# A change to a kernel

A Trainium2 kernel in Tile. Each change is traced through the code before it is run; then its result is given, and at the end why.

## The inputs

From the reference program:

~~~python
D_MODEL = 1024
BATCH = 1
SEQ = 2048
DEPTH = 1
DEC_BATCH = 8
DEC_SEQ = 4
PAST_LEN = 16384
PAGE_SIZE = 128
POOL_WIDTH = D_MODEL // 2
POOL_WINDOWS = (2, 4, 8, 16)
POOL_GROUPS = len(POOL_WINDOWS)
POOL_GROUP_DIM = POOL_WIDTH // POOL_GROUPS
POOL_HIST = max(POOL_WINDOWS) - 1
SSM_WIDTH = D_MODEL // 2
SSM_GROUP_DIM = 16
SSM_GROUPS = SSM_WIDTH // SSM_GROUP_DIM
SSM_STATE = 64
DT_MIN = 0.001
DT_MAX = 0.1
N_BRANCHES = 2
IN_WIDTH = POOL_WIDTH + SSM_WIDTH + N_BRANCHES * D_MODEL
D_FF = -(-8 * D_MODEL // (3 * 256)) * 256
RMS_EPS = 1e-6
kernel_name = 'hybrid_pool_s5_gated_decoder_step'
~~~

The reference program's inputs, by name, type and shape:

~~~text
x_prompt: float32 [1, 2048, 1024]
x_sample: float32 [8, 4, 1024]
state_pool: float32 [1, 8, 15, 512]
state_ssm_re: float32 [1, 8, 32, 64]
state_ssm_im: float32 [1, 8, 32, 64]
norm_mix: float32 [1, 1024]
w_in: float32 [1, 1024, 3072]
pool_w: float32 [1, 4, 128, 128]
pool_scale: float32 [1, 512]
ssm_a_re: float32 [1, 32, 64]
ssm_a_im: float32 [1, 32, 64]
ssm_log_dt: float32 [1, 32]
ssm_b_re: float32 [1, 32, 64, 16]
ssm_b_im: float32 [1, 32, 64, 16]
ssm_c_re: float32 [1, 32, 16, 64]
ssm_c_im: float32 [1, 32, 16, 64]
ssm_d: float32 [1, 512]
glu_w: float32 [1, 512, 512]
glu_b: float32 [1, 512]
w_branch_pool: float32 [1, 512, 1024]
w_branch_ssm: float32 [1, 512, 1024]
w_out: float32 [1, 1024, 1024]
norm_ffn: float32 [1, 1024]
ffn_w_gate: float32 [1, 1024, 2816]
ffn_w_up: float32 [1, 1024, 2816]
ffn_w_down: float32 [1, 2816, 1024]
norm_final: float32 [1024]
~~~

## The kernel

This version passes the check below. Parts that the changes do not touch are left out, as marked.

~~~python
from contextlib import ExitStack
from functools import partial
import concourse.bass as bass
import concourse.tile as tile
from concourse import mybir
from concourse._compat import with_exitstack
from concourse.masks import make_identity
F32 = mybir.dt.float32
F16 = mybir.dt.float16
BF16 = mybir.dt.bfloat16
I32 = mybir.dt.int32
AF = mybir.ActivationFunctionType
OP = mybir.AluOpType
# ... lines 14 to 20 left out
NT = NP_ + NS
D = 1024
KB = D // 128
# ... lines 24 to 27 left out
SUBC = [(i * 256, 256) for i in range(7)] + [(1792, 288)]
XR = [(0, 256), (256, 256), (512, 256), (768, 272)]
BLK = [(i * 128, 128) for i in range(16)] + [(2048, 32)]
class Env:
    pass
def pow2(E, b, n=1, tag="pw", lo=1e-30, hi=1e30):
# ... lines 34 to 40 left out
def split(E, hi, lo, x, s):
    E.nc.scalar.activation(hi, x, AF.Copy, scale=s)
    E.nc.vector.scalar_tensor_tensor(lo, x, s, hi, op0=OP.mult, op1=OP.subtract)
def rstd_of(E, ss, n, w=128):
# ... lines 45 to 51 left out
    for _ in range(3):
# ... lines 53 to 58 left out
        nc.vector.scalar_tensor_tensor(y, a, 1.5, y, op0=OP.add, op1=OP.mult)
    return y
def absmax(E, x, n=1, out=None):
    nc = E.nc
    m = E.small.tile([128, 2], F32, tag="am", name="am")
    nc.vector.tensor_reduce(m[:, 0:1], x, axis=AX.X, op=OP.max, apply_absolute_value=True)
    nc.gpsimd.partition_all_reduce(m[:, 1:2], m[:, 0:1], 128, RMAX)
    return m[:, 1:2]
def pow2_root(E, x, junk, ps, f):
# ... lines 68 to 78 stand in the diff
        nc.tensor.matmul(p[:, 256:257], E.ones, m[:1, 1:2], start=True, stop=True)
        top = p[:, 256:257]
    yield
    nc.vector.tensor_scalar(m[:, 2:3], top, 1e-36, 1e36, op0=OP.max, op1=OP.min)
    nc.vector.tensor_scalar(m[:, 3:4].bitcast(I32), m[:, 2:3].bitcast(I32), 1, None, op0=OP.logical_shift_right)
    nc.vector.tensor_scalar(m[:, 4:5].bitcast(I32), m[:, 3:4].bitcast(I32), 127 << 22, None, op0=OP.add)
    yield pow2(E, m[:, 4:5], 1, "pz")
def bcast_row(E, pool, t, n, name, bufs=None):
    r = pool.tile([128, n], F32, name=name, bufs=bufs)
    E.nc.sync.dma_start(r, bass.AP(tensor=t.tensor, offset=t.offset, ap=[[0, 128], [1, n]]))
    return r
def mm3(nc, q, ah, al, bh, bl, first, last):
    nc.tensor.matmul(q, ah, bh, start=first, stop=False)
    nc.tensor.matmul(q, ah, bl, start=False, stop=False)
    nc.tensor.matmul(q, al, bh, start=False, stop=last)
# ... lines 94 to 99 left out
def put_part(E, ps, eng, part, w, dst, n0, tag):
# ... lines 101 to 103 left out
    eng(dst[:, :, n0:n0 + w], p[:, :, :w])
class Win:
    def __init__(self, E, ctx, w_in, g):
        self.E, self.w = E, w_in
# ... lines 108 to 112 left out
        self.raw = ctx.enter_context(E.tc.tile_pool(name="wraw", bufs=2))
        self.wp = ctx.enter_context(E.tc.tile_pool(name="wpart", bufs=3))
        self.R, self.W = {}, {}
    def load(self, c, half=None):
        if c not in self.R:
            self.R[c] = self.raw.tile([128, KB, 256], F32, name="wr")
        n = slice(0, 256) if half is None else slice(half * 128, half * 128 + 128)
        w = self.w[:, c * 256:(c + 1) * 256].rearrange("(k p) f -> p k f", p=128)
        self.E.nc.sync.dma_start(self.R[c][:, :, n], w[:, :, n])
    def prep(self, c, ps=None, half=None):
        E, nc, t = self.E, self.E.nc, self.R[c]
        if c not in self.W:
            self.W[c] = [self.wp.tile([128, KB, 256], F16, name="w" + v) for v in "hl"] + [[None, None]]
# ... lines 126 to 134 stand in the diff
        nc.vector.tensor_scalar(cc[:, 0:1], inv, 1.0 / SX, None, op0=OP.mult)
        nc.vector.tensor_scalar(cc[:, 1:2], inv, 0.5 / SX, None, op0=OP.mult)
        for i in range(2):
            if half is None or half == i:
                cs[i] = cc
        for k in range(KB):
            if k % 4 == 0:
                yield
            split(E, wh[:, k, n], wl[:, k, n], t[:, k, n], gs[:, k:k + 1])
        yield
    def mm(self, ps, c, cb, xh, xl, n0, w):
        wh, wl, cc = self.W[c]
        q = ps.tile([128, 512], F32, name="mm", tag="mm", bufs=4)
        f, n = slice(cb * 128, cb * 128 + 128), slice(n0, n0 + w)
        for k in range(KB):
            mm3(self.E.nc, q[:, :w], wh[:, k, f], wl[:, k, f], xh[:, k, n], xl[:, k, n], k == 0, k == KB - 1)
        return q, cc[cb]
def norm_in(E, ps, win, x_p, x_s, xh, xl, u_d, s5):
    nc, tc = E.nc, E.tc
    with ExitStack() as ctx:
        ld = ctx.enter_context(tc.tile_pool(name="xld", bufs=5))
        wk = ctx.enter_context(tc.tile_pool(name="xwk", bufs=2))
        X = {}
# ... lines 158 to 166 left out
        win.load(2, 0)
        win.load(2, 1)
        load(1)
        load(2)
        win.load(3)
        load(3)
        def norm(bs):
            w = BLK[bs[0]][1]
            ss = E.small.tile([128, len(bs)], F32, tag=f"ss{len(bs)}", name="ss")
            for i, b in enumerate(bs):
# ... lines 177 to 183 left out
            for i, b in enumerate(bs):
                hi, lo = norm_parts(E, wk, X.pop(b), w, rs[:w, i:i + 1])
                n0 = BLK[b][0]
                T[b] = [partial(put_part, E, ps, nc.scalar.copy, hi, w, xh, n0, "tp"),
                        partial(put_part, E, ps, nc.vector.tensor_copy, lo, w, xl, n0, "s5")]
                yield
        nl = [4]
        T = {}
        def loads_to(b):
            while nl[0] <= min(b, 16):
                load(nl[0])
                nl[0] += 1
        def put(b):
            for f in T.pop(b):
                f()
# ... lines 199 to 210 stand in the diff
        step(w)
        step(g)
        step(w)
        step(g)
# ... lines 215 to 246 stand in the diff
                s5.loads()
            if p == 3:
                win.load(0)
            if p == 5:
                win.load(1)
            if p == 6:
                wp = win.prep(0)
            f = [f for b in nb for f in T.pop(b)] if p else []
# ... lines 255 to 281 stand in the diff
            q, cc = win.mm(ps, c, cb, xh, xl, n0, w)
            o = wk.tile([128, 512], F32, name="go", bufs=3)
            if c < 2:
                dst = u_d[512 + c * 256 + cb * 128:640 + c * 256 + cb * 128]
                nc.scalar.activation(o[:, :w], q[:, :w], AF.Copy, scale=cc[:, 0:1])
# ... lines 287 to 293 stand in the diff
HD = 16
SP = 64
NC = NP_ // L
UC = NC + 16
YC = NC + 8
def tt(E, o, a, b, op):
    E.nc.vector.tensor_tensor(o, a, b, op=op)
def exp_f32(E, pool, x, n, tag):
    nc = E.nc
# ... lines 303 to 317 left out
def sincos_f32(E, pool, x, n):
# ... lines 319 to 341 left out
    for i, (f, o) in enumerate(((s, c), (c, s))):
# ... lines 343 to 355 left out
class S5:
    def __init__(self, E, ctx, ps, w, u_d, y_d, outs):
        self.E, self.ctx, self.ps, self.w, self.u_d, self.y_d, self.outs = E, ctx, ps, w, u_d, y_d, outs
    def loads(self):
        E, nc, w = self.E, self.E.nc, self.w
        K = self.ctx.enter_context(E.tc.tile_pool(name="s5k", bufs=1, side="right", reuse_waits="tile"))
        self.K = K
        n = NG + NG // 2
        P = K.tile([128, 2, L + 1, n], F32, name="pw5")
# ... lines 365 to 367 left out
        BT = K.tile([128, 2, NG, HD], F32, name="bt")
        CT = K.tile([128, 2, NG, HD], F32, name="ct")
        self.dv = dv = K.tile([128, NG], F32, name="dv")
        PV = K.tile([128, 2, L, NG], F32, name="pv5")
# ... lines 372 to 381 left out
        for i, nm in enumerate(("ssm_a_re", "ssm_a_im")):
# ... lines 383 to 387 left out
        BA = s.tile([128, NG, HD], F32, name="ba")
        BB = s.tile([128, NG, HD], F32, name="bb")
# ... lines 390 to 392 left out
        for i, nm in enumerate(("ssm_c_re", "ssm_c_im")):
# ... lines 394 to 397 left out
        for i, nm in enumerate(("state_ssm_re", "state_ssm_im")):
# ... lines 399 to 401 left out
        nc.sync.dma_start(dv[112:128], w["ssm_d"].rearrange("o (g h) -> h (o g)", h=HD))
        self.L = ld, an, BA, BB, bn, cn, sn
    def bload(self, v):
        bn = self.l.tile([NG, 2, SP * HD], F32, name="bn")
        for i, nm in enumerate(("ssm_b_re", "ssm_b_im")):
            self.E.nc.sync.dma_start(bn[:, (i + v) % 2], self.w[nm].rearrange("o g p h -> (o g) (p h)"))
        return bn
    def btr(self, bn, dst):
        p = self.ps.tile([128, 512], F32, name="mm", tag="s5", bufs=2)
        src = bn.rearrange("g r (p h) -> g h (r p)", h=HD)
        for h in range(HD):
            self.E.nc.tensor.transpose(p[:, h * NG:(h + 1) * NG], src[:, h], self.E.id32[:NG, :NG])
        self.E.nc.vector.tensor_copy(dst.rearrange("p g h -> p h g"), p.rearrange("p (h g) -> p h g", g=NG))
    def setup(self):
        E, nc, w, ps = self.E, self.E.nc, self.w, self.ps
        n = NG + NG // 2
        P, EL, S0, S0P, BT, CT, PV = self.P, self.EL, self.S0, self.S0P, self.BT, self.CT, self.PV
        ld, an, BA, BB, bn, cn, sn = self.L
        with self.lx, E.tc.tile_pool(name="s5s", bufs=1, side="right", reuse_waits="tile") as s:
# ... lines 421 to 467 left out
            for j in range(L):
                nc.vector.tensor_copy(PV[:, :, j], P[:, :, L - 1 - j, :NG])
                if j % 4 == 3:
                    yield
            nc.vector.tensor_copy(EL[:, 0:2, 0], P[:, :, L, NG:])
# ... lines 473 to 485 left out
            tb = s.tile([128, NG, HD], F32, name="tb")
            crb = cr[:, :, None].to_broadcast([128, NG, HD])
            cib = ci[:, :, None].to_broadcast([128, NG, HD])
            for i, (x, y, op) in enumerate(((BA, BB, OP.add), (BB, BA, OP.subtract))):
# ... lines 490 to 509 left out
    def pools(self):
        E = self.E
        self.mats = self.ctx.enter_context(E.tc.tile_pool(name="s5m", bufs=1, side="right", reuse_waits="tile"))
        self.wk = self.ctx.enter_context(E.tc.tile_pool(name="s5w", bufs=1, side="right", reuse_waits="tile"))
        self.M = {}
    def outer(self, o, p, b):
        nc = self.E.nc
        t5 = self.mats.tile([128, 8, L, HD], F32, name="t5")
        for i, x in ((0, o), (1, t5)):
            nc.vector.tensor_tensor(x.rearrange("p g j h -> p j g h"), p[:, i][:, :, :, None].to_broadcast([128, L, 8, HD]),
                                    b[:, i][:, None].to_broadcast([128, L, 8, HD]), op=OP.mult)
        f = "p g j h -> p (g j h)"
        nc.vector.tensor_tensor(o.rearrange(f), o.rearrange(f), t5.rearrange(f), op=OP.add)
    def vmat(self, un):
        E, nc, ps, mp = self.E, self.E.nc, self.ps, self.mats
        G = slice(un * 8, un * 8 + 8)
        VT = mp.tile([128, 8, L, HD], F32, name="vt", tag="vt")
        self.outer(VT, self.PV[:, :, :, G], self.BT[:, :, G])
        yield 2 if un < 3 else 1
        V = mp.tile([128, 8, 128], F32, name="v5")
        for h in range(2):
            p = ps.tile([128, 512], F32, name="mm", tag="s5", bufs=2)
            for g in range(4):
                nc.tensor.transpose(p[:, g * 128:(g + 1) * 128], VT[:, h * 4 + g].rearrange("p j h -> p (j h)"), E.id32)
            nc.scalar.copy(V[:, h * 4:h * 4 + 4].rearrange("p g m -> p (g m)"), p)
        p = ps.tile([128, 512], F32, name="mm", tag="s5", bufs=2)
        for g in range(8):
            nc.tensor.matmul(p[:, g * HD:(g + 1) * HD], VT[:, g].rearrange("p j h -> p (j h)"),
                             self.CT[:, 0, un * 8 + g], start=True, stop=True)
        M = mp.tile([128, 8, HD], F32, name="m5")
        nc.scalar.copy(M.rearrange("p g h -> p (g h)"), p[:, :128])
        dd = mp.tile([128, 8, HD], F32, name="dd")
        hi = slice(96, 128)
# ... lines 543 to 558 stand in the diff
        self.outer(O, self.P[:, :, 1:, G], self.CT[:, :, G])
        self.M[un] = (T, O)
        yield 0
    def load(self, un):
        E, nc = self.E, self.E.nc
        U = self.wk.tile([128, 8, UC], F32, name="u5", bufs=2)
        self.U[un] = U
        o = self.u_d.offset + un * 128 * NT
        src = lambda c, n: bass.AP(tensor=self.u_d.tensor, offset=o + c, ap=[[NT, HD], [HD * NT, 8], [1, n]])
        nc.gpsimd.memset(U[64:128, :, NC:NC + 8], 0.0)
        nc.gpsimd.memset(U[0:64, :, NC + 8:], 0.0)
        for j in range(L):
            nc.sync.dma_start(U[HD * j:HD * j + HD, :, 0:NC], src(j * NC, NC))
            if j < 4:
                nc.sync.dma_start(U[HD * j:HD * j + HD, :, NC:NC + 8], src(NP_ + 8 * j, 8))
                nc.sync.dma_start(U[64 + HD * j:64 + HD * j + HD, :, NC + 8:], src(NP_ + 8 * j, 8))
    def states(self, un):
        E, nc, ps, wk = self.E, self.E.nc, self.ps, self.wk
        V, U = self.M[un][0], self.U[un]
        R = [wk.tile([128, 4, UC], F32, name=f"r{i}") for i in range(2)]
        for g in range(8):
            p = ps.tile([128, 512], F32, name="mm", tag="s5", bufs=2)
# ... lines 581 to 587 stand in the diff
        for r in range(4):
            er, ei, en = (self.EL[:, v, k, un * 4 + r:un * 4 + r + 1] for v in range(3))
            for i in range(2):
                nc.vector.scalar_tensor_tensor(o[i][:, r], x[i][:, r], er, a[i][:, r], op0=OP.mult, op1=OP.add)
            for i, e2 in ((0, en), (1, ei)):
                nc.vector.scalar_tensor_tensor(o[i][:, r], x[1 - i][:, r], e2, o[i][:, r], op0=OP.mult, op1=OP.add)
    def scan(self, un, R):
        E, nc, wk = self.E, self.E.nc, self.wk
        pr = slice(un * 4, un * 4 + 4)
# ... lines 597 to 599 left out
        for i, (x, y, op) in enumerate(((s0r, s0i, OP.subtract), (s0i, s0r, OP.add))):
# ... lines 601 to 603 left out
            tt(E, self.fin[:, i, 1:, pr], q[:, 2], R[i][:, :, NC + 8:].rearrange("p r b -> p b r"), OP.add)
        sl = lambda a, b, st: [R[i][:, :, a:b:st] for i in range(2)]
# ... lines 606 to 630 left out
    def outputs(self, un, a):
        E, nc, ps, wk = self.E, self.E.nc, self.ps, self.wk
        pr = slice(un * 4, un * 4 + 4)
        T, O = self.M.pop(un)
        U = self.U.pop(un)
        S = wk.tile([128, 8, YC], F32, name="st5")
        nc.gpsimd.memset(S[:, :, 0:1], 0.0)
        nc.scalar.copy(S[:, :, NC:], self.S0[:, un * 8:un * 8 + 8])
        for i in range(2):
# ... lines 640 to 646 stand in the diff
            nc.tensor.matmul(p[:, :YC], T[:, g].rearrange("p t h -> p (t h)"), U[:, g, :YC], start=True, stop=False)
            nc.tensor.matmul(p[:, :YC], O[:, g].rearrange("p t h -> p (t h)"), S[:, g], start=False, stop=True)
            nc.scalar.copy(Y[:, g], p[:, :YC])
            if g % 4 == 3:
                yield
        nc.vector.tensor_reduce(self.ymx[:, un:un + 1], Y.rearrange("p g c -> p (g c)"), axis=AX.X, op=OP.max,
                                apply_absolute_value=True)
        o = self.y_d.offset + un * 128 * NT
        dst = lambda c, n: bass.AP(tensor=self.y_d.tensor, offset=o + c, ap=[[NT, HD], [HD * NT, 8], [1, n]])
        for t in range(L):
            nc.sync.dma_start(dst(t * NC, NC), Y[HD * t:HD * t + HD, :, 0:NC])
            if t < 4:
                nc.sync.dma_start(dst(NP_ + 8 * t, 8), Y[HD * t:HD * t + HD, :, NC:])
        yield
    def finish(self):
        E, nc, ps, wk = self.E, self.E.nc, self.ps, self.wk
# ... lines 663 to 667 left out
        nc.scalar.copy(o[:, :256], p[:, :256])
        nc.scalar.copy(o[:16, 256:], p[:16, 256:])
# ... lines 670 to 676 left out
    def run(self):
# ... lines 678 to 680 left out
        for un in range(4):
            R = self.states(un)
# ... lines 683 to 687 left out
            yield from self.scan(un, R)
            yield from self.outputs(un, R)
# ... lines 690 to 694 left out
class FFN:
    P = {1: (0, 0), 2: (1, 1), 3: (6, 2), 4: (2, 3), 5: (3, 4), 6: (4, 5), 7: (5, 6)}
    def __init__(self, E, ctx, cf, f_d, fs, inv_hn, kf, wg, wu, wd):
        self.E, self.f_d, self.fs, self.inv_hn, self.kf = E, f_d, fs, inv_hn, kf
        self.wg, self.wu, self.wd = wg, wu, wd
        self.raw = ctx.enter_context(E.tc.tile_pool(name="fraw", bufs=1, side="right", reuse_waits="tile"))
# ... lines 701 to 703 left out
        self.R, self.W, self.C = {}, {}, {}
# ... lines 705 to 707 left out
    def load(self, i):
# ... lines 709 to 711 left out
        for nm, w in (("gr", self.wg), ("ur", self.wu)):
            r = self.raw.tile([128, KB, 128], F32, name=nm)
            nc.sync.dma_start(r, w[:, c].rearrange("(k p) f -> p k f", p=128))
            t.append(r)
        self.R[i] = t
# ... lines 717 to 720 left out
    def stat(self, i, d):
        E, nc = self.E, self.E.nc
        m = E.small.tile([128, 6], F32, tag="fm", name="fm")
        for j, t in enumerate((*(t.rearrange("p k f -> p (k f)") for t in self.R[i]), d)):
# ... lines 725 to 734 left out
        s, inv = pow2(E, b, 4, "pf", 2.0 ** -48, 1e18)
# ... lines 736 to 738 left out
        tt(E, c[:, 2:3], s[:, 0:1], inv[:, 1:2], OP.mult)
        nc.vector.tensor_scalar(c[:, 3:4], c[:, 2:3], -1.0, None, op0=OP.mult)
        nc.vector.tensor_scalar(c[:, 6:8], inv[:, 0:2], self.inv_hn, 4.0, op0=OP.mult, op1=OP.mult)
# ... lines 742 to 745 left out
        E, nc = self.E, self.E.nc
# ... lines 747 to 752 left out
    def prep(self, i):
        E, nc, c = self.E, self.E.nc, self.C[i]
        g, u = self.R.pop(i)
        f = "p k f -> p (k f)"
        a11, a12, a21, a22 = (t[:, k:k + 4].rearrange(f) for t in (g, u) for k in (0, 4))
        W = self.wp.tile([128, 2, 7, 512], F16, name="W")
        self.W[i] = W
        S = [self.cmb().rearrange("p (j n) -> p j n", j=2) for j in range(2)]
        s1, s2, s3, s4 = (t[:, j] for t in S for j in range(2))
        src = {0: (slice(0, 2), g.rearrange(f), c[:, 0:1]), 3: (slice(3, 5), S[0].rearrange(f), c[:, 1:2]),
               5: (slice(5, 7), S[1].rearrange(f), c[:, 1:2]), 2: (slice(2, 3), a22, c[:, 1:2])}
        def hi(k):
            o, x, s = src[k]
            nc.scalar.activation(W[:, 0, o].rearrange(f), x, AF.Copy, scale=s)
        def lo(k):
            o, x, s = src[k]
            o = [W[:, v, o].rearrange(f) for v in range(2)]
            nc.vector.scalar_tensor_tensor(o[1], x, s, o[0], op0=OP.mult, op1=OP.subtract)
        hi(0)
        tt(E, s1, a21, a22, OP.add)
        nc.vector.scalar_tensor_tensor(s2, a11, c[:, 3:4], s1, op0=OP.mult, op1=OP.add)
        yield
        hi(3)
        lo(0)
        yield
        nc.vector.scalar_tensor_tensor(s3, a11, c[:, 2:3], a21, op0=OP.mult, op1=OP.subtract)
        nc.vector.scalar_tensor_tensor(s4, a12, c[:, 2:3], s2, op0=OP.mult, op1=OP.subtract)
        hi(2)
        yield
        lo(2)
        hi(5)
        if i + 1 < NF:
            self.load(i + 1)
        yield
        lo(3)
        yield
        lo(5)
    def work(self, i):
        yield from self.prep(i + 1)
# ... lines 792 to 800 left out
    def tick(self):
        if self.bg is not None:
            next(self.bg, None)
    def part(self, i, r, first):
        E, nc, tmp = self.E, self.E.nc, self.tmp
# ... lines 806 to 809 left out
        bank = lambda: (self.px.tile([128, 512], F32, name="pa", bufs=2) if first else
                        self.ps.tile([128, 512], F32, name="p", bufs=6))[:, :w]
        def mm(q, p, begin, end):
            a, b = self.P[p]
            for k in range(4):
                ka = slice(k * 128, k * 128 + 128)
                for v, (x, y) in enumerate(((0, 0), (0, 1), (1, 0))):
                    nc.tensor.matmul(q, W[:, x, a, ka], X[b][:, y, k, :w], start=begin and k == v == 0,
                                     stop=end and k == 3 and v == 2, skip_group_check=True)
        def gate(g, nm):
            t = T(nm)
            nc.scalar.activation(t, g, AF.Tanh, scale=c[:, 4:5])
            nc.scalar.activation(t, t, AF.Identity, scale=c[:, 5:6], bias=c[:, 5:6])
# ... lines 823 to 833 left out
        nc.scalar.copy(p1, x)
        y = bank()
        mm(y, 5, True, False)
        nc.scalar.copy(p5, y)
        self.tick()
        mm(x, 6, False, False)
        nc.scalar.copy(u, x)
# ... lines 841 to 844 left out
        nc.scalar.copy(v, x)
# ... lines 846 to 857 left out
    def flush(self, i, g):
        s, j = divmod(i, 2 * NJ) if i < 2 * NJ else (1, i - 2 * NJ)
        self.E.nc.sync.dma_start(self.f_d[s][4 * g:4 * g + 4, :, j].rearrange("b p h n -> p b h n"), self.F[i % 2][g])
    def up(self, ctx, cf, X, F):
        E, nc = self.E, self.E.nc
# ... lines 863 to 866 left out
        for _ in self.prep(0):
            pass
        X[0] = []
        for j, src in enumerate(self.x_d):
            t = xp.tile([128, 2, 4, 256], F16, name=f"x0{j}")
            nc.sync.dma_start(t, src)
            X[0].append(t)
        self.tm2 = pool(cf, "ftm2", 2)
        self.ps = pool(cf, "fps", 2, space=PSUM)
        n = NF - 2
        with E.tc.manual_schedule(engines=IN_ORDER):
            for i in range(n):
                self.bg = self.work(i)
                for j, r in enumerate((1, 2, 3, 0)):
                    self.part(i, r, i == 0 and r in (1, 2))
                    if j == 2:
                        self.flush(i, 1)
                for _ in self.bg:
                    pass
                self.flush(i, 0)
        self.bg = None
        for j, (i, r) in enumerate(((n, 1), (n, 2), (n + 1, 2), (n + 1, 1), (n, 3), (n, 0), (n + 1, 3), (n + 1, 0))):
# ... lines 889 to 891 left out
            if j == 0:
                for _ in self.bg:
                    pass
                self.begin()
            if j > 3:
                self.flush(i, r // 2)
# ... lines 898 to 908 left out
        E, nc = self.E, self.E.nc
# ... lines 910 to 919 left out
    def wload(self, j):
        nc = self.E.nc
        t = []
        for c, nm in enumerate(("gr", "ur")):
# ... lines 924 to 926 left out
            t.append(r)
        self.R[j] = t
    def piece(self, j, w):
        return self.B[j][0] if w == 0 else self.B[j][(w + 1) // 2][:, (w + 1) % 2]
    def wprep(self, j):
        E, nc = self.E, self.E.nc
        (r0, r1), s = self.R.pop(j), self.sd[:, 0, 2 * j:2 * j + 1]
# ... lines 934 to 945 left out
        split(E, b[:, 0], b[:, 1], r0[:, 0], s)
        nc.gpsimd.tensor_tensor(Ta[:, 1], r0[:, 1], r0[:, 0], op=OP.subtract)
        nc.gpsimd.tensor_tensor(Tb[:, 1], r1[:, 1], r0[:, 1], op=OP.subtract)
# ... lines 949 to 960 left out
    def asplit(self, n):
        if n >= len(SEQ):
            return
        E, nc = self.E, self.E.nc
        k, A = SEQ[n][3], self.A.pop(n)
# ... lines 966 to 974 left out
        for x, o in ((A[:, :k, :, 0].rearrange("p a c n -> p c a n"), slice(0, 2)), (a22, 2), (S, slice(3, 7))):
            nc.scalar.copy(Q[:, 0, o][..., :k, :], x)
            tt(E, Q[:, 1, o][..., :k, :], x, Q[:, 0, o][..., :k, :], OP.subtract)
        self.aload(n + 3)
    def hload(self, s, b):
        if s < 2:
            self.H[s, b] = [self.xp.tile([128, 2, 512], F32, name=f"xq{3 + 2 * (b % 2) + i}") for i in range(2)]
            for i, h in enumerate(self.H[s, b]):
# ... lines 983 to 985 left out
    def down(self, ctx, gfin_d, yp, ys):
        E, nc = self.E, self.E.nc
        pool = lambda nm, b, **k: ctx.enter_context(E.tc.tile_pool(name=nm, bufs=b, reuse_waits="tile", **k))
        self.wx, wk = pool("wx", 5), pool("dwk", 1)
        self.ps = pool("dps", 8, space=PSUM)
        self.S = lambda: wk.tile([128, D], F32, name="S")
        self.yp, self.ys, self.wk = yp, ys, wk
# ... lines 993 to 995 left out
        for s in range(2):
            for b in range(8):
                nb = (s, b + 1) if b < 7 else (s + 1, 0)
                q = {p: self.ps.tile([128, 512], F32, name="pd") for p in self.ORDER}
                for g, (j, k) in enumerate(SETS[s]):
# ... lines 1001 to 1007 left out
                    if g == 0:
                        self.hload(*nb)
# ... lines 1010 to 1012 left out
                    Q = self.Q.pop(n - 1)
# ... lines 1014 to 1017 left out
                    for p in self.ORDER:
                        a, w = self.P[p]
                        for A, i, o in items:
                            W = self.piece(i, w)
# ... lines 1022 to 1028 left out
                if (s, b) == (0, 0):
                    f = self.fs.rearrange("p k h n -> p k (h n)")
                    nc.scalar.copy(fx[:, :, :NS], f)
# ... lines 1032 to 1035 left out
    def join(self, s, b, q):
        E, nc, K = self.E, self.E.nc, self.K[:, 1:2]
        h = self.H.pop((s, b))
# ... lines 1039 to 1044 left out
        nc.scalar.activation(p1, q[1], AF.Copy, scale=K)
# ... lines 1046 to 1048 left out
        nc.scalar.activation(p5, q[5], AF.Copy, scale=K)
# ... lines 1050 to 1067 left out
    def norm(self, h, b, w, order=(0, 1), halves=False):
        E, nc = self.E, self.E.nc
        ss = E.small.tile([128, 2], F32, tag="ss2", name="ss")
        for o in order:
# ... lines 1072 to 1083 left out
    def sample(self, s, fx):
        E, nc, K = self.E, self.E.nc, self.K[:, 1:2]
        q = self.ps.tile([128, KB, 2, NS], F32, name="pd")
        for e in range(KB):
# ... lines 1088 to 1090 left out
            for x, (W, k) in enumerate(items):
                first, end = x == 0, x == len(items) - 1
                for v in ((1, 0) if end else (0, 1)):
                    nc.tensor.matmul(q[:, e, 0] if v else q[:, e].rearrange("p v n -> p (v n)"), W[:, v, ec],
                                     fx[:, k, :NS] if v else fx[:, k], start=first and v == 0, stop=end and v == 0)
        t = self.wk.tile([128, KB, NS], F32, name=f"hs{s}")
        nc.scalar.activation(t, q[:, :, 0], AF.Copy, scale=K)
# ... lines 1098 to 1106 left out
        E, nc, t, h = self.E, self.E.nc, self.hs, self.hx
# ... lines 1108 to 1126 left out
class Pool:
    def __init__(self, E, ctx, ps, w, u_d, a_d, outs):
        self.E, self.ps, self.w, self.u_d, self.a_d, self.outs = E, ps, w, u_d, a_d, outs
        nc = E.nc
        self.K = K = ctx.enter_context(E.tc.tile_pool(name="plk", bufs=1, side="right", reuse_waits="tile"))
        self.wk = ctx.enter_context(E.tc.tile_pool(name="plw", bufs=1, side="right", reuse_waits="tile"))
# ... lines 1133 to 1139 left out
        for g, wd in enumerate(WIN):
# ... lines 1141 to 1143 left out
        self.last = K.tile([48, 512], F32, name="plast")
# ... lines 1145 to 1147 left out
    def load(self, g):
        up = self.wk.tile([128, NT], F32, name="up", bufs=2)
        self.E.nc.sync.dma_start(up, self.u_d[512 + g * 128:512 + (g + 1) * 128])
        self.UP[g] = up
    def mix(self, g):
        E, nc, wk = self.E, self.E.nc, self.wk
        up = self.UP.pop(g)
# ... lines 1155 to 1157 left out
        for lv in range(g + 1):
            sh = 1 << lv
            nx = wk.tile([128, L, NC], F32, name="lv", bufs=2)
            if sh < L:
                tt(E, nx[:, sh:], cur[:, sh:], cur[:, :L - sh], OP.add)
                tt(E, nx[:, :sh, 1:], cur[:, :sh, 1:], cur[:, L - sh:, :NC - 1], OP.add)
                nc.scalar.copy(nx[:, :sh, 0:1], cur[:, :sh, 0:1])
            else:
                tt(E, nx[:, :, 1:], cur[:, :, 1:], cur[:, :, :NC - 1], OP.add)
                nc.scalar.copy(nx[:, :, 0:1], cur[:, :, 0:1])
# ... lines 1168 to 1170 left out
        f1 = wk.tile([128, L, 2], F32, name="f1")
# ... lines 1172 to 1180 left out
        nc.scalar.copy(ex[:, :, :HIST], hp[:, :8 * HIST].rearrange("p (b k) -> p b k", k=HIST))
        nc.scalar.copy(ex[:, :, HIST:], us)
# ... lines 1183 to 1189 left out
        for i, (n0, w) in enumerate(SUB):
            q = self.ps.tile([128, 512], F32, name="mm", tag="s5", bufs=2)
            nc.tensor.matmul(q[:, :w], self.pw[:, g], df[:, n0:n0 + w], start=True, stop=True)
            a = wk.tile([128, 512], F32, name="ao", bufs=2)
            nc.scalar.activation(a[:, :w], q[:, :w], AF.Copy, scale=self.scl[:, g:g + 1])
            nc.vector.tensor_reduce(self.amx[:, g * 5 + i:g * 5 + i + 1], a[:, :w], axis=AX.X, op=OP.max,
                                    apply_absolute_value=True)
            nc.sync.dma_start(self.a_d[g * 128:(g + 1) * 128, n0:n0 + w], a[:, :w])
        yield
        cp = wk.tile([128, 48], F32, name="pc")
        nc.vector.tensor_copy(cp[:, :16].rearrange("p (c j) -> p j c", j=L), u3[:, :, NC - 2:])
# ... lines 1201 to 1203 left out
        nc.scalar.copy(self.last[:, g * 128:(g + 1) * 128], hp[:48, :128])
# ... lines 1205 to 1213 left out
    def finish(self):
        E, nc = self.E, self.E.nc
        op, os = self.outs
        nc.sync.dma_start(op[0, 0], self.last[1:16])
        for j in range(4):
            nc.sync.dma_start(os[0, :, HIST - 4 + j], self.last[16 + 8 * j:24 + 8 * j])
# ... lines 1220 to 1222 left out
class Branch:
    def __init__(self, E, ctx, w, y_d, a_d, g_d):
        self.E, self.w, self.y_d, self.a_d, self.g_d = E, w, y_d, a_d, g_d
        right = dict(side="right", reuse_waits="tile")
        self.wk = ctx.enter_context(E.tc.tile_pool(name="bwk", bufs=2, **right))
        self.wp = ctx.enter_context(E.tc.tile_pool(name="bw", bufs=1, **right))
    def weights(self, raw):
        E, nc, w = self.E, self.E.nc, self.w
        f = "p k f -> p (k f)"
        def part(nm, src):
# ... lines 1233 to 1235 left out
            s, inv = pow2(E, m)
# ... lines 1237 to 1240 left out
            nc.vector.tensor_copy(c[:, 0:1], inv)
# ... lines 1242 to 1249 left out
        for c in range(4):
            def src(r, c=c):
                for i, nm in enumerate(("w_branch_pool", "w_branch_ssm")):
                    nc.sync.dma_start(r[:, :, i * 256:(i + 1) * 256],
                                      w[nm][0, :, c * 256:(c + 1) * 256].rearrange("(k p) f -> p k f", p=128))
            self.wb.append(part(f"wb{c}", src))
            yield
    def scales(self):
        E, nc = self.E, self.E.nc
        K = E.const.tile([128, 12], F32, name="bk")
# ... lines 1260 to 1269 left out
        s, inv = pow2(E, b[:, 0:3], 3)
        nc.vector.tensor_copy(K[:, 0:2], s[:, 0:2])
        nc.vector.tensor_scalar(K[:, 2:3], s[:, 1:2], 0.25, None, op0=OP.mult)
        nc.vector.scalar_tensor_tensor(K[:, 3:4], inv[:, 0:1], 0.25, self.glu[2][:, 0:1], op0=OP.mult, op1=OP.mult)
        nc.vector.tensor_copy(K[:, 4:5], s[:, 2:3])
        nc.vector.tensor_copy(K[:, 5:6], inv[:, 2:3])
        t = E.small.tile([128, 1], F32, tag="bt1", name="bt1")
        nc.vector.scalar_tensor_tensor(t, inv[:, 1:2], 0.5, s[:, 2:3], op0=OP.mult, op1=OP.mult)
        for i in range(4):
            tt(E, K[:, 6 + i:7 + i], t, c[i][:, 0:1], OP.mult)
        E.inv_m = K[:, 5:6]
    def glu_tile(self, ps, n0, w, tag="mm", bufs=8):
        E, nc, wk, K = self.E, self.E.nc, self.wk, self.K
        n = slice(n0, n0 + w)
# ... lines 1284 to 1286 left out
        for i in range(2):
# ... lines 1288 to 1292 left out
            nc.scalar.activation(q1, q1, AF.Tanh, scale=0.7978845608028654)
# ... lines 1294 to 1307 left out
        gh, gl, _ = self.glu
        for e in range(4):
# ... lines 1310 to 1314 left out
            nc.scalar.activation(t[:, :w], p[:, :w], AF.Tanh, bias=self.gb[:, e:e + 1], scale=K[:, 3:4])
# ... lines 1316 to 1318 left out
    def merge_tile(self, ps, i, ah, al, bh, bl, nxt):
        E, nc, wk, K = self.E, self.E.nc, self.wk, self.K
        n0, w = SUBC[i]
        late = None
        def put(d, g):
            k = K[:, 6 + d // 2:7 + d // 2]
            split(E, self.M[i][0][:, d], self.M[i][1][:, d], g[:, 0, :256], k)
            if w > 256:
                split(E, self.Ms[0][:, d], self.Ms[1][:, d], g[:, 0, 256:], k)
        for d in range(8):
            g = wk.tile([128, 2, w], F32, name="g", tag="g", bufs=3)
            nc.sync.dma_start(g, bass.AP(tensor=self.g_d.tensor, offset=self.g_d.offset + d * 128 * NT + n0,
                                         ap=[[NT, 128], [D * NT, 2], [1, w]]))
            wh, wl, _ = self.wb[d // 2]
            for j, (xh, xl) in enumerate(((ah, al), (bh, bl))):
                c = slice(j * 256 + (d % 2) * 128, j * 256 + (d % 2) * 128 + 128)
                p = ps.tile([128, 512], F32, name="mm", tag="mm", bufs=8)
                for k in range(4):
                    mm3(nc, p[:, :w], wh[:, k, c], wl[:, k, c], xh[:, k], xl[:, k], k == 0, k == 3)
                nc.vector.scalar_tensor_tensor(g[:, j], g[:, j], 1.0, p[:, :w], op0=OP.add, op1=OP.mult)
            tt(E, g[:, 0], g[:, 0], g[:, 1], OP.add)
            if late:
                put(*late)
            late = (d, g)
            if d == 3 and nxt:
                next(nxt)
        put(*late)
class Out:
    def __init__(self, E, wp, w):
        self.E, self.wp, self.w = E, wp, w
    def weights(self, raw):
        E, nc = self.E, self.E.nc
# ... lines 1351 to 1353 left out
        for o in range(2):
            self.W.append([self.wp.tile([128, KB, 512], F16, name=f"wo{v}{o}") for v in "hl"])
        for c in range(4):
            t = raw.tile([128, KB, 256], F32, name="br")
            nc.sync.dma_start(t, self.w["w_out"][0, :, c * 256:(c + 1) * 256].rearrange("(k p) f -> p k f", p=128))
            s, inv = pow2(E, absmax(E, t.rearrange(f)))
            cc = slice((c % 2) * 256, (c % 2) * 256 + 256)
            split(E, *(v[:, :, cc] for v in self.W[c // 2]), t, s)
            nc.vector.tensor_copy(self.c[:, c:c + 1], inv)
            yield
    def run(self, ps, wk, x_p, x_s, gffn, sh, M, Ms, X, h_d, spare):
        E, nc = self.E, self.E.nc
        cm = E.const.tile([128, 4], F32, name="cm")
        nc.vector.tensor_scalar(cm, self.c, E.inv_m, None, op0=OP.mult)
        late = None
        for p in (*range(7), 8, 7):
            x = [wk.tile([128, D], F32, name="x", bufs=4) for i in range(2)]
            T = wk.tile([128, 3, 512], F32, name="T", bufs=1)
            if p < 8:
                w = 128
                for x1, b in zip(x, (p, p + 8)):
                    nc.sync.dma_start(x1, row_ap(x_p, b))
                    mh, ml = M[b // 2]
# ... lines 1377 to 1387 left out
            else:
# ... lines 1389 to 1397 left out
                for o in range(4):
                    oo = slice(o * 2 * NS, (o + 1) * 2 * NS)
                    nc.scalar.activation(t[:, oo], q[:, oo], AF.Copy, scale=cm[:, o:o + 1])
                for i, x1 in enumerate(x):
# ... lines 1402 to 1411 left out
            for i in range(2):
                ss = E.small.tile([128, 1], F32, tag="ss1", name="ss")
                nc.scalar.activation(T[:w, 0:2].rearrange("p a n -> p (a n)"), x[i][:w], AF.Square, accum_out=ss[:w])
                r.append(rstd_of(E, ss[:w], 1, w))
                if i == 0 and late:
                    self.put(ps, X, *late)
# ... lines 1418 to 1428 left out
        self.put(ps, X, *late)
    def put(self, ps, X, p, w, hi, lo):
        E, nc = self.E, self.E.nc
        xt, n0 = X(p)
        for i in range(7):
            q = ps.tile([128, 2, 4, 128], F16, name="tp", tag="tp", bufs=2)
            for v, part in enumerate((hi, lo)):
                for k in range(4):
                    nc.tensor.transpose(q[:, v, k, :w], part[:w, i, k * 128:(k + 1) * 128], E.id16[:w, :w])
            (nc.scalar.copy if i in (1, 2, 3, 5, 6) else nc.vector.tensor_copy)(xt[i][:, :, :, n0:n0 + w], q[:, :, :, :w])
# ... lines 1439 to 1445 left out
def trunk(ctx, tc, w, outs):
    E = Env()
    E.tc, E.nc = tc, tc.nc
    nc = E.nc
    enter = lambda c, **k: c.enter_context(tc.tile_pool(**k))
    E.const = enter(ctx, name="const", bufs=1)
    E.small = enter(ctx, name="small", bufs=4)
    dram = enter(ctx, name="dram", bufs=1, space=DRAM)
    u_d = dram.tile([1024, NT], F32, name="u_d")
    y_d = dram.tile([512, NT], F32, name="y_d")
    a_d = dram.tile([512, NT], F32, name="a_d")
    g_d = dram.tile([2 * D, NT], F32, name="g_d")
# ... lines 1458 to 1460 left out
    E.id16 = E.const.tile([128, 128], F16, name="id16")
    E.id32 = E.const.tile([128, 128], F32, name="id32")
    make_identity(nc, E.id16)
    make_identity(nc, E.id32)
    E.cnt = E.const.tile([128, 16], F32, name="cnt")
    nc.gpsimd.iota(E.cnt.rearrange("p (j c) -> p j c", c=2), pattern=[[1, 8], [8, 2]], base=1, channel_multiplier=0,
                   allow_small_or_imprecise_dtypes=True)
    E.ones = E.const.tile([1, 128], F32, name="ones")
# ... lines 1469 to 1474 left out
        setattr(E, nm, E.const.tile([128, 1], F32, name=nm))
# ... lines 1476 to 1478 left out
    with ExitStack() as cx:
        xp = enter(cx, name="xn", bufs=1)
        xh = xp.tile([128, KB, NT], F16, name="xh")
        xl = xp.tile([128, KB, NT], F16, name="xl")
        ps = enter(cx, name="psb", bufs=2, space=PSUM)
        win = Win(E, cx, w_in, w["norm_mix"])
        go = enter(cx, name="gout", bufs=2)
        with ExitStack() as cs:
            s5 = S5(E, cs, ps, w, u_d, y_d, [(outs[3], outs[6]), (outs[4], outs[7])])
            with E.tc.manual_schedule(engines=IN_ORDER):
                norm_in(E, ps, win, w["x_prompt"], w["x_sample"], xh, xl, u_d, s5)
            s5.pools()
# ... lines 1491 to 1506 stand in the diff
            with E.tc.manual_schedule(engines=IN_ORDER):
                for n in s5.run():
                    put(1 if n is None else n)
        with ExitStack() as cs:
            pool = Pool(E, cs, ps, w, u_d, a_d, (outs[2], outs[5]))
            for _ in pool.run():
                put(1)
        cb = ctx.enter_context(ExitStack())
        br = Branch(E, cb, w, y_d, a_d, g_d)
        for _ in br.weights(win.raw):
            put(1)
        br.scales()
        put(4)
        nxt = br.glu_tile(ps, *SUBC[0], "s5", 2)
        parts = next(nxt)
        put(5)
        next(nxt)
        put(100)
    fsp = enter(ctx, name="fsp", bufs=1, **left)
    fs = fsp.tile([128, NF, 2, 16], F32, name="fs")
    mp = enter(ctx, name="mx", bufs=16, **left)
    cf = ctx.enter_context(ExitStack())
    slot = lambda k, n: mp.tile([128, k, n], F16, name="m")
    order = (0, 4, 1, 5, 2, 6, 3, 7)
    with ExitStack() as cm:
        op = enter(cm, name="wo", bufs=1, **left)
        br.M = M = {}
        for i in order:
            M[i] = [slot(KB, 256) for v in "hl"]
        br.Ms = Ms = [op.tile([128, KB, NS], F16, name="ms" + v) for v in "hl"]
        out = Out(E, op, w)
        with cb:
            ps = enter(cb, name="psc", bufs=2, space=PSUM, reuse_waits="tile")
            wsteps = out.weights(enter(cb, name="braw", bufs=1, **right))
            for j, i in enumerate(order):
                cur, nxt = parts, None
                if j + 1 < len(order):
                    nxt = br.glu_tile(ps, *SUBC[order[j + 1]])
                    parts = next(nxt)
                br.merge_tile(ps, i, *cur, nxt)
                next(wsteps, None)
# ... lines 1548 to 1550 left out
        X = {}
# ... lines 1552 to 1567 left out
        with ExitStack() as co:
# ... lines 1569 to 1574 left out
            s, inv = pow2(E, gm[:, 1:2])
            nc.vector.tensor_copy(sc[:, 0:1], s)
            nc.vector.tensor_copy(sc[:, 1:2], inv)
            for i in (1, 0):
                ffn.load(i)
                for _ in ffn.stat(i, ffn.wdrow(i)):
                    pass
            ffn.pair(0)
            out.run(ps, wk, w["x_prompt"], w["x_sample"], gf, sc[:, 0:1], M, Ms, place, h_d,
                    lambda: ffn.raw.tile([128, D], F32, name="cmb", tag="cmb", bufs=2))
    ffn.xp, ffn.h_d = xp, h_d
    ffn.mx = mp
    F = [[mp.tile([128, 4, 2, 128], F32, name="m") for g in range(2)] for i in range(2)]
# ... lines 1588 to 1590 left out
def kernel(**inputs):
# ... lines 1592 to 1600 left out
    outs = [nc.dram_tensor(f"out_{i}_dram", s, mybir.dt.from_np(np.dtype(d)), kind="ExternalOutput").ap()
            for i, (s, d) in enumerate(_OUTS)]
# ... lines 1603 to 1606 left out
~~~

## The check

Each version is built for the chip and then run in the instruction-level simulator with its race detector on. The run must end, and the outputs must be finite and agree with the reference within bounds. A version can fail by a data race, a semaphore race, a deadlock, NaN or inf, wrong values, a read of memory that it has not written, or a refusal by the build. The simulator fills memory that was never written with NaN and refuses most reads of bytes that still belong to an earlier tile. Tile gives a tile its slot at its first write; tiles of one tag take their slots in the order in which the code first writes them, while other ready work may be reordered; a deadlock over slots is found when the kernel is built.

## Change 1, to the kernel above

~~~diff
--- before.py
+++ after.py
@@ -68,11 +68,13 @@
     nc = E.nc
     m = E.small.tile([128, 6], F32, tag="pr", name="pr")
     nc.scalar.activation(junk, x, AF.Square, accum_out=m[:, 0:1])
-    nc.vector.tensor_tensor(m[:, 0:1], m[:, 0:1], f, op=OP.mult)
     if ps is None:
+        yield
+        nc.vector.tensor_tensor(m[:, 0:1], m[:, 0:1], f, op=OP.mult)
         nc.gpsimd.partition_all_reduce(m[:, 1:2], m[:, 0:1], 128, RMAX)
         top = m[:, 1:2]
     else:
+        nc.vector.tensor_tensor(m[:, 0:1], m[:, 0:1], f, op=OP.mult)
         p = ps.tile([128, 512], F32, name="mm", tag="s5", bufs=2)
         nc.tensor.transpose(p[:1, :128], m[:, 0:1], E.id32)
         nc.vector.tensor_reduce(m[:1, 1:2], p[:1, :128], axis=AX.X, op=OP.max)
@@ -126,9 +128,11 @@
         n = slice(0, 256) if half is None else slice(half * 128, half * 128 + 128)
         wh, wl, cs = self.W[c]
         root = pow2_root(E, t[:, :, n], wh[:, :, n].bitcast(BF16), ps, self.g2[:, 1:2])
-        next(root)
-        yield
-        s, inv = next(root)
+        r = next(root)
+        while r is None:
+            yield
+            r = next(root)
+        s, inv = r
         gs = E.small.tile([128, KB], F32, tag="gs", name="gs")
         nc.vector.tensor_scalar(gs, self.g, s, None, op0=OP.mult)
         cc = E.small.tile([128, 2], F32, tag="wc", name="wc", bufs=6)
@@ -199,12 +203,19 @@
         def step(g, n=1):
             for _ in range(n):
                 next(g, None)
+        last = []
+        def flush():
+            while last:
+                last.pop()()
         def cols(n0, w, c, cb):
             q, cc = win.mm(ps, c, cb, xh, xl, n0, w)
-            o = wk.tile([128, 288], F32, name="uo", bufs=3)
-            nc.scalar.activation(o[:, :w], q[:, :w], AF.Copy, scale=cc[:, 0:1])
             r0 = (c - 2) * 256 + cb * 128
-            nc.scalar.dma_start(u_d[r0:r0 + 128, n0:n0 + w], o[:, :w])
+            def out():
+                o = wk.tile([128, 288], F32, name="uo", bufs=3)
+                nc.scalar.activation(o[:, :w], q[:, :w], AF.Copy, scale=cc[:, 0:1])
+                flush()
+                last.append(lambda: nc.scalar.dma_start(u_d[r0:r0 + 128, n0:n0 + w], o[:, :w]))
+            return out
         setup = s5.setup()
         g, w = norm([0]), win.prep(2, ps, 0)
         step(g)
@@ -215,32 +226,35 @@
         step(w)
         put(0)
         step(w)
+        o = [cols(0, 128, 2, 0)]
         g, w = norm([1]), win.prep(2, ps, 1)
         step(g)
         step(w)
         step(g)
         step(w)
+        o.pop()()
         step(g)
-        cols(0, 128, 2, 0)
         step(w, 2)
         loads_to(5)
         put(1)
+        o = [cols(0, 128, 2, 1), cols(128, 128, 2, 0), cols(128, 128, 2, 1)]
         g, w = norm([2, 3]), win.prep(3, ps)
         step(g)
+        o[0]()
         step(w)
         step(g)
-        cols(0, 128, 2, 1)
+        o[1]()
         step(w)
-        step(g, 2)
-        cols(128, 128, 2, 0)
+        step(g)
+        o[2]()
+        step(g)
+        put(2)
         step(w, 2)
-        put(2)
-        cols(128, 128, 2, 1)
         put(3)
         w = None
         for p in range(8):
             bs = [2 * p + 4, 2 * p + 5] if p < 6 else [16] if p == 6 else []
-            nb = [b for b in (2 * p + 2, 2 * p + 3) if p and b < 16] + ([16] if p == 7 else [])
+            nb = [b for b in (2 * p + 2, 2 * p + 3) if p and b < 16]
             g = norm(bs) if bs else iter(())
             loads_to(2 * p + 9)
             if p == 0:
@@ -255,27 +269,28 @@
             cc = ((2, 0), (2, 1), (3, 0), (3, 1))
             n0, w = (p * 256, 256)
             if p == 7:
-                for x in f:
-                    x()
                 w = 288
             step(g)
             for j, (c, cb) in enumerate(cc):
                 if p == 0 and j < 2:
                     step(g)
                     continue
-                cols(n0, w, c, cb)
-                if p < 7:
-                    for x in (f[:1], f[1:3], f[3:], ())[j]:
-                        x()
+                o = cols(n0, w, c, cb)
+                for x in (f[:1], f[1:3], f[3:], ())[j]:
+                    x()
+                if p == 6 and j == 2:
+                    put(16)
+                o()
                 step(g)
-                if p == 6:
+                if p == 6 or (p, j) == (7, 0):
                     step(wp)
                 if p > 0:
                     step(setup)
             step(g, 4)
+        flush()
         for _ in setup:
             pass
-def chunk(E, ps, wk, win, c, xh, xl, u_d, g_d):
+def chunk(E, ps, wk, win, c, xh, xl, u_d, g_d, last):
     nc = E.nc
     for cb in range(2):
         for n0, w in SUB:
@@ -287,7 +302,9 @@
             else:
                 dst = g_d[(c - 4) * 256 + cb * 128:(c - 4) * 256 + cb * 128 + 128]
                 nc.scalar.activation(o[:, :w], q[:, :w], AF.Tanh, scale=cc[:, 1:2])
-            nc.sync.dma_start(dst[:, n0:n0 + w], o[:, :w])
+            while last:
+                last.pop()()
+            last.append(partial(nc.scalar.dma_start, dst[:, n0:n0 + w], o[:, :w]))
             yield
 L = 8
 NG = 32
@@ -543,16 +560,16 @@
         tt(E, dd[hi], self.dv[hi, G][:, :, None].to_broadcast([32, 8, HD]),
            E.id32[hi, None, 112:128].to_broadcast([32, 8, HD]), OP.mult)
         tt(E, M[hi], M[hi], dd[hi], OP.add)
-        self.M[un] = (V, M)
+        TT = mp.tile([128, L, 8, HD], F32, name="tt5", tag="vt")
+        nc.gpsimd.memset(TT, 0.0)
+        for t in range(L):
+            nc.sync.dma_start(TT[0:HD * (t + 1), t], M[HD * (L - 1 - t):128])
+        self.M[un] = (V, TT)
         yield 0
     def tmat(self, un):
         E, nc, mp = self.E, self.E.nc, self.mats
         G = slice(un * 8, un * 8 + 8)
-        V, M = self.M[un]
-        TT = mp.tile([128, L, 8, HD], F32, name="tt5", tag="vt")
-        nc.gpsimd.memset(TT, 0.0)
-        for t in range(L):
-            nc.sync.dma_start(TT[0:HD * (t + 1), t], M[HD * (L - 1 - t):128])
+        V, TT = self.M[un]
         T = mp.tile([128, 8, L, HD], F32, name="t")
         nc.scalar.copy(T.rearrange("p g t h -> p t g h"), TT)
         O = mp.tile([128, 8, L, HD], F32, name="o5")
@@ -581,7 +598,7 @@
             nc.tensor.matmul(p[:, :UC], V[:, g], U[:, g], start=True, stop=True)
             e = (g % 2) * 64
             for i in range(2):
-                nc.scalar.copy(R[i][e:e + 64, g // 2], p[i * 64:i * 64 + 64, :UC])
+                (nc.vector.tensor_copy if i else nc.scalar.copy)(R[i][e:e + 64, g // 2], p[i * 64:i * 64 + 64, :UC])
         return R
     def cmul_add(self, un, k, o, x, a):
         nc = self.E.nc
@@ -640,7 +657,7 @@
             nc.vector.tensor_copy(self.fin[:, i, 0, pr], a[i][:, :, NC - 1])
             for e in range(2):
                 nc.vector.tensor_copy(S[i * 64:i * 64 + 64, e::2, 1:NC], a[i][e * 64:e * 64 + 64, :, 0:NC - 1])
-        yield (3, 2, 2, 2)[un]
+        yield (3, 2, 2, 4)[un]
         Y = wk.tile([128, 8, YC], F32, name="y5")
         for g in range(8):
             p = ps.tile([128, 512], F32, name="mm", tag="s5", bufs=2)
@@ -1491,16 +1508,18 @@
             def chunks():
                 order = (0, 1, *range(4, 12))
                 win.load(order[2])
-                first = win.prep(order[1])
+                first, last = win.prep(order[1]), []
                 for i, c in enumerate(order):
                     wp = win.prep(order[i + 2]) if i + 2 < len(order) else iter(())
-                    for k, _ in enumerate(chunk(E, ps, go, win, c, xh, xl, u_d, g_d)):
-                        if i == 0 and k < 4:
+                    for k, _ in enumerate(chunk(E, ps, go, win, c, xh, xl, u_d, g_d, last)):
+                        if i == 0 and k < 5:
                             next(first)
-                        if k in (4, 6, 8, 9):
+                        if k in (1, 3, 7, 8, 9) if i else k > 4:
                             next(wp, None)
                         if k == 5 and i + 3 < len(order):
                             win.load(order[i + 3])
+                        if i == len(order) - 1 and k == 9:
+                            last.pop()()
                         yield
             work = chunks()
             put = lambda n: [next(work, None) for _ in range(n)]
~~~

### Trace

1. The hunks in order.
- `pow2_root`: an extra `yield` when `ps is None`; the multiply by `f` moves into both branches. Tag "pr".
- `Win.prep`: loops on `next(root)` until a value arrives.
- `cols`: the matmuls issue at once; the copy into "uo" (bufs=3) is deferred into `out`, and the store to `u_d` is deferred by one tile through `last`.
- Prologue of `norm_in`: `cols` calls move earlier. Tag "mm", bufs=4.
- p loop: `put(16)` moves to p=6, j=2; an extra `step(wp)` at (7,0); a final `flush()`.
- `chunk`: stores to `u_d`/`g_d` are deferred by one tile and move to the scalar queue. Tag "go", bufs=3.
- `vmat`/`tmat`: the build of `TT` (tag "vt") moves into `vmat`.
- `states`: the i=1 PSUM copy moves to VectorE.
- `outputs`: the last yield goes from 2 to 4.
- `chunks`: new step schedule for `first` and `wp`; a final `last.pop()()`.

2. Steps of `prep`. With `ps`, the first `next(root)` gives None, so prep yields; the second gives the value. This matches the old count. S1 is the root, S2 the scales up to the yield at k=0, S3 splits 0-3, S4 splits 4-7.
Without `ps` there are two Nones: S1 Square, S2 multiply and all-reduce, S3 scales, S4 splits 0-3, S5 splits 4-7. A sixth `next` raises StopIteration.

3. Is each `prep` finished before its weights are read?
- `prep(2, ps, 0)`: `step(w)` at lines 211, 213, before `put(0)`, and after it. That makes four, all before `cols(0, 128, 2, 0)`, which needs `xh[:, :, 0:128]` from `put(0)`. Both are in place.
- `prep(2, ps, 1)`: 1+1+2 = 4, then `put(1)`, then three `cols` on columns 0:128 and 128:256. Blocks 0 and 1 are written and `cs[1]` is set.
- `prep(3, ps)`: 1+1+2 = 4, before p=0, j=2.
- `prep(0)`: four steps at p=6 and one at (7,0) make five. `wp` is set only at p == 6 and survives into p=7.
- `first`: k=0..4 is exactly five `next` calls with no default; the fifth stops at the closing `yield`, so no StopIteration.

4. Norm steps. `norm` yields at least once per block in the second loop; the yields of lines 177 to 183 are left out. `norm([0])` gets three `step(g)` (lines 210, 212, 214) before `put(0)`, and `norm([2, 3])` got four before `put(2)` and `put(3)`. The new code gives `norm([1])` three and `norm([2, 3])` four.
At p=6, `norm([16])` is a one-block norm. It gets `step(g)` before the loop and after j=0 and j=1, so three steps precede `put(16)` at j=2, and `T[16]` exists.

5. Block writes at p=7. `nb` = [16, 17] filtered by `b < 16` is empty, so `f` is empty and the slices do nothing. Columns 1792:2080 need blocks 14, 15 and 16. Blocks 14 and 15 are put at p=6 (`nb` = [14, 15], f[0], f[1:3], f[3]); block 16 is put at p=6, j=2. All precede the reads.
At p=6, j=2, `put(16)` follows f[3], so the parts of block 14 are consumed and those of block 15 are issued ahead of it. The hi/lo tiles of block 16 are made at the third step, after j=1: block 14 hi and lo and block 15 hi are put, block 15 lo is pending. The step timing of `norm([16])` relative to `f` equals the old loop, where `x()` then `step(g)` ran in the same order, so slot demand in `xwk` does not grow.

6. "mm" slots, bufs=4. The worst point has three tiles written before any copy (the list `o` of three); the earlier one was copied by `o.pop()()`. Three is under four. The copies `o[0]()..o[2]()` wait on PE work that needs only `put(1)` and the S4 splits, all issued earlier. `prep(3, ps)` uses tag "s5", and its transpose queues behind those matmuls on PE without a cycle.
`cc` (tag "wc", bufs=6) is read later by one step; few are live.

7. "uo" slots, bufs=3. Tile n is written, then `flush()` issues the store of n-1, then n is queued. Tile n needs the slot of n-3, whose store was issued after activation n-2, earlier on the scalar queue. `last` never holds more than one entry. The lambda closes over `o`, `r0`, `n0`, `w` of its own call. The closing `flush()` stores the last tile inside the pool scope and before `s5.load` reads `u_d[0:512]`.

8. `chunks` schedule. `SUB` has five entries (`amx` index `g * 5 + i`), so k runs 0..9. For i=0, `k > 4` gives k=5..9, five steps; for i>0, (1, 3, 7, 8, 9) gives five. `prep(order[i+2])` finishes a full chunk before use.
Slots of "wpart", bufs=3: the Square writes `wh` at S1. At i=0, chunks 0, 1 and 4 are live; at i, chunks i, i+1, i+2 are live, and the slot comes from i-1, whose matmuls are all issued. Three fit.
Slots of "wraw", bufs=2: `load(order[i+3])` at k=5 takes the slot of `order[i+1]`, whose splits ended in chunk i-1 (for i=0, `first` ends at k=4, before k=5). `load(4)` takes the slot of R[0], now finished at (7,0).
Tag "pr": `m` lives from S1 to S3, across other work. Only preps are shown allocating it, and bufs is 4.

9. Deferred stores against DRAM readers. Does a reader precede the delayed store in program order?
- `Pool.load` reads `u_d[512:1024]` from chunks 0 and 1, tiles 1..20; the last store issues at tile 21. The yields of `s5.run` come first: `outputs` alone gives 9 + 4×3 = 21 before the change and 23 after, plus `vmat` and `scan`. Tile 21 is passed before `Pool` starts.
- `g_d` is read in `merge_tile`, after `put(100)` drains the generator; `last.pop()()` at i=9, k=9 runs before the final yield.
- `br.weights(win.raw)` takes tiles from "wraw" too.
Scalar-issued plain fp32 DMAs are legal; the Trainium skill, page "DMA: Bandwidth & Descriptors", lists ACT as an HWDGE issuer.

10. Tag "vt", bufs=1. `TT` needs the slot of `VT`. All readers of `VT` (transposes and matmuls) are issued earlier in `vmat`. `M` is complete after `tt(E, M[hi], ...)`. The next `VT` needs `TT` released by the copy in `tmat`. In the old code `vmat(un+1)` before `tmat(un)` would have overwritten nothing in the dictionary, but `M` and `V` have one slot each, and `M` was read in `tmat(un)`, so the copy into the next `M` waits for that read, and `vmat(un+1)` likely follows `tmat(un)`. That order frees `TT` before the next `VT`. The first half of `vmat(un+1)` writes only `VT` and `t5` and could sit before `tmat(un)`: the old `VT(un+1)` would then hold the slot that `TT(un)` needs until its second half, which needs `M(un)` released after `TT(un)`, a cycle. The passing code therefore excludes it. Lines 678 to 680, 683 to 687 and 690 to 694 are left out.

11. `states`. ScalarE reads `p[0:64]` and VectorE reads `p[64:128]` of one bank. The Trainium skill, page "PSUM — Partial Sum Buffer", states that different quadrants of one bank run clean, and Tile orders same-bank pairs within a tile. One input, 64 partitions, start 64 to start `e` in {0, 64}; `outputs` holds a VectorE copy with the same shift.

12. Weighing. Step counts, slots and store order all close. The riskiest new access is the deferred store of "go" tiles against later DRAM readers, closed by `last.pop()()` at i=9, k=9 and by the yield count of step 9. The remaining risk is a slot deadlock under the in-order schedule, which steps 6 to 10 did not find. The forecast is a pass.

Verdict before the run: it passes the check (chance of passing: 82 in 100).

### Result

The version passed the check. It also gave the right result on a Trainium2 chip.

## Why change 1 passed

A near version read memory that it had not written, or went out of bounds:

~~~text
RuntimeError: Attempt to read data for sbuf tensor wl_1789 (id: 189) accessed memory that's uninitialized
~~~

From that version to this one:

~~~diff
--- before.py
+++ after.py
@@ -283,5 +283,5 @@
                 o()
                 step(g)
-                if p == 6:
+                if p == 6 or (p, j) == (7, 0):
                     step(wp)
                 if p > 0:
@@ -561,5 +561,4 @@
            E.id32[hi, None, 112:128].to_broadcast([32, 8, HD]), OP.mult)
         tt(E, M[hi], M[hi], dd[hi], OP.add)
-        E, nc = self.E, self.E.nc
         TT = mp.tile([128, L, 8, HD], F32, name="tt5", tag="vt")
         nc.gpsimd.memset(TT, 0.0)
~~~

The weakest place is the step count of `win.prep(0)`, which runs with `ps is None`. The change adds a `yield` to `pow2_root` in that branch, so `prep` needs five `next` calls where it needed four: Square, multiply and all-reduce, scales up to the yield at k=0, splits k=0..3, splits k=4..7.

The loop over `cc` at p == 6 gives four `step(wp)`. The fifth comes from `if p == 6 or (p, j) == (7, 0)`. It issues `split(E, wh[:, k, n], wl[:, k, n], ...)` for k=4..7 before chunk 0 is multiplied.

The near version kept `if p == 6:`. Its generator stopped at the yield before k=4, and no printed line resumes it, since `chunks` binds its own `wp`. `Win.mm` runs k over all 8 blocks and reads `wh[:, k, f]` and `wl[:, k, f]`. `wh` held bytes from the Square, which writes it as `junk`; `wl[:, 4:8]` was never written. That fits the message naming `wl_1789` as uninitialized; the message gives no chunk, but the one differing line with an effect steps `win.prep(0)` (the other hunk drops a repeated assignment of `E` and `nc`), so the tile is that of chunk 0.

The rule comes from the code: every generator step that writes bytes a read needs must be issued before that read. On a chip the near version would multiply stale bytes (not run).

The trace in hindsight. The forecast was right. Steps 2 and 3 decided it: five steps without `ps`, and "four steps at p=6 and one at (7,0) make five". The near version confirms that count. Step 12 ranked the deferred "go" store as riskiest; the line shown to matter is `(p, j) == (7, 0)`.

One argument in step 10 does not hold: the cycle it draws through `M(un)` is not in the printed code, since `VT` is last read by the transposes and matmuls, which write PSUM and come before the copy into `M`. The order of `vmat` and `tmat` is settled by the pass, not by that cycle.

Steps 4 and 5 rested on the left-out yields of `norm` and on `norm_parts`. Step 8 took five entries of `SUB` from `g * 5 + i`. Steps 9 and 10 rested on the left-out lines of `S5.run`. The pass settles these doubts and the slot deadlock left open in step 12.

To carry over. When a change adds a `yield` to a generator that emits instructions, recount the `next` calls at every site that drives it, branch by branch, and check that the last step writing the bytes that a read needs is issued before that read.
